# A change to a kernel

A Trainium2 kernel in raw Bass for eight cores. Each change is traced through the code before it is run; then its result is given, and at the end why.

## The inputs

From the reference program:

~~~python
D_MODEL = 1024
BATCH = 16
SEQ = 2048
DEPTH = 1
HEAD_DIM = 64
HEADS_PER_GROUP = 8
DILATED_GROUPS = ((128, 1), (512, 4), (2048, 16))
N_ATTN_HEADS = HEADS_PER_GROUP * len(DILATED_GROUPS)
ATTN_QKV_WIDTH = N_ATTN_HEADS * HEAD_DIM
ATTN_OUT_WIDTH = HEADS_PER_GROUP * HEAD_DIM
N_FOURIER_GROUPS = 4
FOURIER_GROUP_DIM = 128
FOURIER_WIDTH = N_FOURIER_GROUPS * FOURIER_GROUP_DIM
D_FF = 4 * D_MODEL
NUM_BUCKETS = 32
REL_MAX_DISTANCE = 1024
Q_OFF = 0
K_OFF = Q_OFF + ATTN_QKV_WIDTH
V_OFF = K_OFF + ATTN_QKV_WIDTH
F_OFF = V_OFF + ATTN_QKV_WIDTH
GA_OFF = F_OFF + FOURIER_WIDTH
GF_OFF = GA_OFF + D_MODEL
IN_WIDTH = GF_OFF + D_MODEL
DEEPNORM_ALPHA = (2 * DEPTH) ** 0.25
DEEPNORM_BETA = (8 * DEPTH) ** -0.25
LN_EPS = 1e-5
NEG_INF = -1e30
def setup_inputs(seed: int = 0) -> dict:
    key = jax.random.key(seed)
    ks = jax.random.split(key, 16)
    f32 = jnp.float32
    nrm = lambda k, shape, scale: jax.random.normal(k, shape, f32) * scale
    return {
        "x": nrm(ks[0], (BATCH, SEQ, D_MODEL), 1.0),
        "rel_bias": nrm(ks[1], (NUM_BUCKETS, N_ATTN_HEADS), 0.1),
        "w_in": nrm(ks[2], (DEPTH, D_MODEL, IN_WIDTH), D_MODEL ** -0.5),
        "w_fourier_out": nrm(ks[3], (DEPTH, FOURIER_WIDTH, D_MODEL), DEEPNORM_BETA * FOURIER_WIDTH ** -0.5),
        "w_attn_out": nrm(ks[4], (DEPTH, ATTN_OUT_WIDTH, D_MODEL), DEEPNORM_BETA * ATTN_OUT_WIDTH ** -0.5),
        "w_out": nrm(ks[5], (DEPTH, D_MODEL, D_MODEL), DEEPNORM_BETA * D_MODEL ** -0.5),
        "ln1_g": 1.0 + nrm(ks[6], (DEPTH, D_MODEL), 0.02),
        "ln1_b": nrm(ks[7], (DEPTH, D_MODEL), 0.02),
        "w_up": nrm(ks[8], (DEPTH, D_MODEL, D_FF), D_MODEL ** -0.5),
        "b_up": nrm(ks[9], (DEPTH, D_FF), 0.02),
        "w_down": nrm(ks[10], (DEPTH, D_FF, D_MODEL), DEEPNORM_BETA * D_FF ** -0.5),
        "b_down": nrm(ks[11], (DEPTH, D_MODEL), 0.02),
        "ln2_g": 1.0 + nrm(ks[12], (DEPTH, D_MODEL), 0.02),
        "ln2_b": nrm(ks[13], (DEPTH, D_MODEL), 0.02),
    }
~~~

## The kernel

This version passes the check below. Parts that the changes do not touch are left out, as marked.

~~~python
import numpy as np
import ml_dtypes
import concourse.bass as bass
import concourse.mybir as mybir
from concourse.bass_utils import run_bass_kernel_spmd
F32 = mybir.dt.float32
BF16 = mybir.dt.bfloat16
AF = mybir.ActivationFunctionType
ALU = mybir.AluOpType
NCORES = 8
S = 2048
D = 1024
NSEQ = 2
DFF = 4096
ALPHA = 2.0 ** 0.25
EPS = 1e-5
NEG = -30000.0
GROUPS = ((128, 1), (512, 4), (2048, 16))
POOL_BYTES = 206 * 1024
TABW = 16 * 512 + 8 * 128
class Res:
    __slots__ = ("name", "writers", "readers", "inherit", "excl")
    def __init__(self, name, inherit=(), excl=False):
        self.name = name
        self.excl = excl
        self.writers = []
        self.readers = []
        self.inherit = list(inherit)
class Op:
    __slots__ = ("eng", "fn", "deps", "dma", "sem", "val", "signal", "idx")
class KB:
    ENGS = ("pe", "act", "dve", "pool", "sp")
    def __init__(self, nc):
        self.nc = nc
        self.ops = {e: [] for e in self.ENGS}
        self.n = 0
        self.ndma = 0
        self.NDMASEM = 16
        self.nsw = 0
        self.dma_last = [None] * self.NDMASEM
        self.dma_cnt = [0] * self.NDMASEM
        self.out_dmas = []
    def op(self, eng, fn, reads=(), writes=(), dma=False, is_out=False):
        o = Op()
        o.eng, o.fn, o.dma, o.signal, o.idx = eng, fn, dma, False, self.n
        self.n += 1
        deps = []
        for r in reads:
            deps += r.inherit
            deps += r.writers
            if r.excl:
                deps += [q for q in r.readers if q.eng != eng]
        for r in writes:
            deps += r.inherit
            deps += r.writers
            deps += r.readers
        if dma and eng == "pool":
            o.sem, o.val = ("sw", self.nsw), 16
            self.nsw += 1
            o.signal = True
        elif dma:
            j = self.ndma % self.NDMASEM
            self.ndma += 1
            if self.dma_last[j] is not None:
                deps.append(self.dma_last[j])
            self.dma_cnt[j] += 1
            o.sem, o.val = j, 16 * self.dma_cnt[j]
            self.dma_last[j] = o
            o.signal = True
        else:
            o.sem, o.val = None, None
        seen = set()
        o.deps = []
        for d in deps:
            if d.idx in seen or d is o:
                continue
            seen.add(d.idx)
            if d.eng == "pe" and eng == "pe" and not d.dma:
                continue
            o.deps.append(d)
            d.signal = True
        for r in reads:
            r.readers.append(o)
        for r in writes:
            r.writers = [o]
            r.readers = []
            r.inherit = []
        self.ops[eng].append(o)
        if is_out:
            self.out_dmas.append(o)
        return o
    def emit(self):
        nc = self.nc
        esem = {e: nc.alloc_semaphore("s_" + e) for e in self.ENGS}
        dsem = {j: nc.alloc_semaphore("d_%d" % j) for j in range(self.NDMASEM)}
        for j in range(self.nsw):
            dsem[("sw", j)] = nc.alloc_semaphore("w_%d" % j)
# ... lines 98 to 106 left out
        def run(e, eng):
            waited = {}
            for o in self.ops[e]:
                for d in o.deps:
                    if d.dma:
                        key, sem, val = ("d", d.sem), dsem[d.sem], d.val
                    else:
                        key, sem, val = ("e", d.eng), esem[d.eng], d.val
                    if waited.get(key, 0) >= val:
# ... lines 116 to 128 left out
            def _(eng):
                run("sp", eng)
            @block.scalar
            def _(eng):
                run("act", eng)
            @block.vector
            def _(eng):
                run("dve", eng)
            @block.gpsimd
            def _(eng):
                run("pool", eng)
            @block.tensor
            def _(eng):
                run("pe", eng)
class Mem:
    def __init__(self, nc):
        self.pool = nc.alloc_sbuf_tensor("pool", [128, POOL_BYTES // 4], F32)
        self.regions = []
        self.top = 0
        self.htop = POOL_BYTES
        self.marks = []
    def mark(self):
        self.marks.append((self.top, len(self.regions)))
    def release(self):
        top, n = self.marks.pop()
        for i in range(n, len(self.regions)):
            self.regions[i][3] = False
        self.top = top
    def alloc(self, name, nbytes, nres=1, high=False):
        nbytes = (nbytes + 31) // 32 * 32
        if high:
            self.htop -= nbytes
            start = self.htop
        else:
            start = self.top
            self.top += nbytes
        assert self.top <= self.htop, (name, self.top, self.htop, nbytes)
        inherit = []
        for (s, e, rs, alive) in self.regions:
            if (not alive) and s < start + nbytes and start < e:
                for r in rs:
                    inherit += r.writers + r.readers + r.inherit
        rs = [Res("%s_%d" % (name, i), inherit) for i in range(nres)]
        self.regions.append([start, start + nbytes, rs, True])
        return start, rs
    def reuse(self, name, start, nbytes, nres=1):
        inherit = []
        for reg in self.regions:
            if reg[0] < start + nbytes and start < reg[1]:
                reg[3] = False
                for r in reg[2]:
                    inherit += r.writers + r.readers + r.inherit
        rs = [Res("%s_%d" % (name, i), inherit) for i in range(nres)]
        self.regions.append([start, start + nbytes, rs, True])
        return rs
    def add_late(self, ops, start, end):
        for (s, e, rs, alive) in self.regions:
            if alive and s < end and start < e:
                for r in rs:
                    r.inherit += ops
    def view(self, off, dtype, shape, parts=128, p0=0):
        n = 1
        for s_ in shape:
            n *= s_
        assert off % 4 == 0
        if dtype == F32:
            ap = self.pool[p0:p0 + parts, off // 4: off // 4 + n]
        else:
            assert n % 2 == 0
            ap = self.pool[p0:p0 + parts, off // 4: off // 4 + n // 2].bitcast(BF16)
        if len(shape) == 1:
            return ap
        names = ["a%d" % i for i in range(len(shape))]
        pat = "p (%s) -> p %s" % (" ".join(names), " ".join(names))
        kw = {names[i]: shape[i] for i in range(1, len(shape))}
        return ap.rearrange(pat, **kw)
def t5_buckets(rel):
    half = 16
    ret = np.where(rel > 0, half, 0)
    n = np.abs(rel)
    max_exact = half // 2
    n_f = np.maximum(n, 1).astype(np.float32)
    large = max_exact + (np.log(n_f / max_exact) / np.log(1024 / max_exact) * (half - max_exact)).astype(np.int32)
    large = np.minimum(large, half - 1)
    return (ret + np.where(n < max_exact, n, large)).astype(np.int32)
def build(debug=None, nseq=NSEQ):
    nc = bass.Bass("TRN2", target_bir_lowering=False)
    kb = KB(nc)
    mem = Mem(nc)
    def din(name, shape, dt=F32):
        return nc.dram_tensor(name, list(shape), dt, kind="ExternalInput").ap()
    x_d = din("x", [NSEQ, S, D])
    wqk_d = din("wqk", [12, 2, 128, 8, 128])
    wv_d = din("wv", [3, 128, 8, 512])
    wf_d = din("wf", [128, 8, 512])
    wg_d = din("wg", [16, 128, 8, 128])
    wao_d = din("wao", [128, 4, D])
# ... lines 226 to 238 left out
    out_d = nc.dram_tensor("out", [NSEQ, S, D], F32, kind="ExternalOutput").ap()
    dbg_d = None
    if debug is not None:
        dbg_d = nc.dram_tensor("dbg", list(debug[1]), debug[2], kind="ExternalOutput").ap()
    banks = [nc.alloc_psum_tensor("bank%d" % i, [128, 512], F32) for i in range(8)]
    bres = [Res("bank%d" % i, excl=True) for i in range(8)]
    bank_free = list(range(8))
    def next_bank():
        i = bank_free.pop(0)
        return banks[i], bres[i]
    def bfree(br):
        i = bres.index(br)
        assert i not in bank_free
        bank_free.append(i)
    def palloc(name, dtype, shape, parts=128, nres=1, high=False):
        n = 1
        for s_ in shape:
            n *= s_
        off, rs = mem.alloc(name, n * (4 if dtype == F32 else 2), nres, high)
        return mem.view(off, dtype, shape, parts), rs, off
    identf, identf_r, _ = palloc("identf", F32, [128])
    identb, identb_r, _ = palloc("identb", BF16, [128])
    onesf, onesf_r, _ = palloc("onesf", F32, [64])
    ccsc, ccsc_r, _ = palloc("ccsc", BF16, [256])
    pvec, pvec_r, _ = palloc("pvec", F32, [72])
    g2b, g2b_r, _ = palloc("g2b", F32, [D])
    b2b, b2b_r, _ = palloc("b2b", F32, [D])
    mhalf, mhalf_r, _ = palloc("mhalf", F32, [8])
    def dma(eng, out, in_, reads=(), writes=(), is_out=False):
        return kb.op(eng, lambda e: e.dma_start(out=out, in_=in_), reads, writes, dma=True, is_out=is_out)
    dma("sp", identf, identf_d, writes=identf_r)
    dma("sp", identb, identb_d, writes=identb_r)
# ... lines 271 to 280 left out
    def evac_copy(out, in_, reads, writes, scale=None, eng=None):
        if eng is None:
            eng = ("act", "dve")[evac_rr[0] % 2]
            evac_rr[0] += 1
        if eng == "act":
            if scale is None:
                return kb.op("act", lambda e: e.activation(out=out, in_=in_, func=AF.Copy), reads, writes)
            return kb.op("act", lambda e: e.activation(out=out, in_=in_, func=AF.Copy, scale=scale), reads, writes)
        if scale is None:
            return kb.op("dve", lambda e: e.tensor_copy(out=out, in_=in_), reads, writes)
        return kb.op("dve", lambda e: e.tensor_scalar(out=out, in0=in_, scalar1=scale, scalar2=None, op0=ALU.mult),
                     reads, writes)
    def mm(out, lhsT, rhs, start, stop, reads, writes, skip=False):
        if skip:
            return kb.op("pe", lambda e: e.matmul(out, lhsT, rhs, start=start, stop=stop, skip_group_check=True),
                         reads, writes)
        return kb.op("pe", lambda e: e.matmul(out, lhsT, rhs, start=start, stop=stop), reads, writes)
    def tr(out, in_, reads, writes):
        return kb.op("pe", lambda e: e.transpose(out, in_, identf), list(reads) + identf_r, writes)
    class Ring:
        def __init__(self, n, nbuf, load):
            self.n, self.nbuf, self.load, self.nxt = n, nbuf, load, 0
        def need(self, k):
            lim = min(self.n - 1, k + self.nbuf - 1)
            while self.nxt <= lim:
                self.load(self.nxt, self.nxt % self.nbuf)
                self.nxt += 1
    wout_s = nc.dram_tensor("wout_s", [128, 8 * D], BF16).ap()
    wup_s = nc.dram_tensor("wup_s", [8, 128, 8 * 512], BF16).ap()
    wdn_s = nc.dram_tensor("wdn_s", [8, 128, 32 * 128], BF16).ap()
    wout_sr = [Res("wout_s")]
    wup_sr = [Res("wup_s%d" % i) for i in range(8)]
    wdn_sr = [Res("wdn_s%d" % i) for i in range(8)]
    cast_jobs = [(wup_s[i], wup_d[i].rearrange("p c n -> p (c n)"), [wup_sr[i]]) for i in range(8)]
    cast_jobs.insert(2, (wout_s, wout_d.rearrange("p c n -> p (c n)"), wout_sr))
    cast_jobs += [(wdn_s[i], wdn_d[i].rearrange("p c n -> p (c n)"), [wdn_sr[i]]) for i in range(8)]
    def emit_scratch_casts(n):
        for _ in range(n):
            if cast_jobs:
                o_, i_, r_ = cast_jobs.pop(0)
                dma("pool", o_, i_, writes=r_)
    den_s = nc.dram_tensor("den_s", [1, 2 * S], F32).ap()
    rden_s = nc.dram_tensor("rden_s", [1, 2 * S], F32).ap()
    den_sr = [Res("den_s")]
    rden_sr = [Res("rden_s")]
    class _Stop(Exception):
        pass
    def finish_debug(ap, rs):
        dma("sp", dbg_d, ap, reads=rs, is_out=True)
        raise _Stop()
    late_stores = []
    try:
        for s in range(nseq):
            mem.mark()
            mem.mark()
            xT, xT_r, _ = palloc("xT", BF16, [8, S], nres=16)
            attnT, attnT_r, _ = palloc("attnT", BF16, [4, S], nres=4)
            xs, xs_r, _ = palloc("xs", F32, [3, D], nres=3, high=True)
            xs_ring = Ring(16, 3, lambda k, b: dma("sp", xs[:, b, :], x_d[s, k * 128:(k + 1) * 128, :],
                                                   writes=[xs_r[b]]))
            xs_ring.need(0)
            if late_stores:
                n0 = kb.n
                for fn_ in late_stores[0]:
                    fn_()
                late_ops = [o for o in kb.ops["sp"] if o.idx >= n0]
                mem.add_late(late_ops, late_stores[1], late_stores[2])
                late_stores.clear()
            mem.mark()
            wv, wv_r, wv_off = palloc("wv", BF16, [2, 8, 512], nres=2)
            wf = mem.view(wv_off, BF16, [8, 512])
            wf_r = []
            mem.mark()
            tab, tab_r, _ = palloc("tab", BF16, [TABW])
            V, V_r, _ = palloc("V", BF16, [3, 16, 8, 65], nres=3)
            Vm = V.rearrange("p g c h e -> p (g c h) e")[:, :, 64:65]
            kb.op("dve", (lambda Vm: lambda e: e.memset(Vm, 1.0))(Vm), writes=V_r)
            wqk, wqk_r, _ = palloc("wqk", BF16, [2, 2, 8, 128], nres=2)
            pair_order = [4 * g + pp for pp in range(4) for g in range(3)]
            def load_wqk(k, b):
                dma("pool", wqk[:, b], wqk_d[pair_order[k]].rearrange("a p c n -> p a c n"), writes=[wqk_r[b]])
            wqk_ring = Ring(12, 2, load_wqk)
            wv_ring = Ring(3, 2, lambda k, b: dma("pool", wv[:, b], wv_d[k], writes=[wv_r[b]]))
            dma("pool", wv[:, 0], wv_d[0], writes=[wv_r[0]])
            wv_ring.nxt = 1
            dma("pool", wqk[:, 0], wqk_d[pair_order[0]].rearrange("a p c n -> p a c n"), writes=[wqk_r[0]])
            wqk_ring.nxt = 1
            dma("pool", tab, tab_d, writes=tab_r)
            wv_ring.need(0)
            wqk_ring.need(0)
            late = []
            def v_chunk(g, d, nkc, c):
                for _ in v_chunk_steps(g, d, nkc, c, None):
                    pass
            def v_chunk_steps(g, d, nkc, c, eng):
                seg, kc = c // nkc, c % nkc
                t0 = (128 * kc) * d + seg
                bk, br = next_bank()
                for dc in range(8):
                    if d == 1:
                        lhsT = xT[:, dc, t0:t0 + 128]
                    else:
                        lhsT = xT[:, dc, t0:t0 + 127 * d + 1:d]
                    mm(bk[:, :], lhsT, wv[:, g % 2, dc, :], dc == 0, dc == 7, xT_r + [wv_r[g % 2]], [br])
                    if dc == 7:
                        def ev(bk=bk, br=br):
                            evac_copy(V[:, g, c, :, 0:64], bk[:, :].rearrange("p (h e) -> p h e", h=8), [br],
                                      [V_r[g]], eng=eng)
                            bfree(br)
                        if eng is None:
                            ev()
                        else:
                            late.append(ev)
                    yield
            for tt in range(16):
                xs_ring.need(tt)
                b = tt % 3
                for half in range(2):
                    bk, br = next_bank()
                    for j in range(4):
                        dc = half * 4 + j
                        tr(bk[:, j * 128:(j + 1) * 128], xs[:, b, dc * 128:(dc + 1) * 128], [xs_r[b]], [br])
                    evac_copy(xT[:, half * 4:half * 4 + 4, tt * 128:(tt + 1) * 128],
                              bk[:, :].rearrange("p (j t) -> p j t", j=4), [br], [xT_r[tt]])
                    bfree(br)
                if tt >= 1:
                    v_chunk(0, 1, 16, tt - 1)
            v_chunk(0, 1, 16, 15)
            if debug is not None and debug[0] == "xT" and s == 0:
                finish_debug(xT, xT_r)
            kb.op("act", lambda e: e.activation(out=tab, in_=tab, func=AF.Exp), tab_r, tab_r)
            for reg in mem.regions:
                if reg[0] >= mem.htop:
                    reg[3] = False
            mem.htop = POOL_BYTES
            acc, acc_r, _ = palloc("acc", F32, [2, S], parts=65, nres=2)
            qk, qk_r, _ = palloc("qk", BF16, [2, 2, S], nres=4)
            PT, PT_r, _ = palloc("PT", BF16, [4, 512], nres=4)
            rd, rd_r, _ = palloc("rd", F32, [32])
            rbc, rbc_r, _ = palloc("rbc", F32, [2, S], parts=64)
            def norm_dma():
                dma("sp", den_s, acc[64:65, :, :].rearrange("o e t -> o (e t)"), reads=acc_r, writes=den_sr)
                dma("sp", rd, den_s.rearrange("o (p j) -> (o p) j", j=32), reads=den_sr, writes=rd_r)
                kb.op("dve", lambda e: e.reciprocal(out=rd, in_=rd), rd_r, rd_r)
                dma("sp", rden_s.rearrange("o (p j) -> (o p) j", j=32), rd, reads=rd_r, writes=rden_sr)
                dma("sp", rbc.rearrange("p e t -> p (e t)"), rden_s.to_broadcast([64, 2 * S]), reads=rden_sr, writes=rbc_r)
            def norm_mul(pp_):
                for e2 in range(2):
                    for tq in range(4):
                        cs = slice(tq * 512, (tq + 1) * 512)
                        kb.op("dve", (lambda cs, e2: lambda e: e.tensor_tensor(
                            out=attnT[64 * e2:64 * e2 + 64, pp_, cs], in0=acc[0:64, e2, cs], in1=rbc[:, e2, cs],
                            op=ALU.mult))(cs, e2), [acc_r[e2]] + rbc_r, [attnT_r[pp_]])
            pt_cnt = [0]
            pending_norm = None
            pairs = [(pp, g) for pp in range(4) for g in range(3)]
            def proj_steps(k, eng=None):
                d = GROUPS[pairs[k][1]][1]
                wb = k % 2
                wqk_ring.need(k)
                for which in range(2):
                    for tq in range(4):
                        bk, br = next_bank()
                        for dc in range(8):
                            mm(bk[:, :], wqk[:, wb, which, dc, :], xT[:, dc, tq * 512:(tq + 1) * 512],
                               dc == 0, dc == 7, xT_r + [wqk_r[wb]], [br])
                            if dc == 7:
                                dst = qk[:, wb, which, :].rearrange("p (r l) -> p r l", r=d)[
                                    :, :, tq * 512 // d:(tq + 1) * 512 // d]
                                src = bk[:, :].rearrange("p (m r) -> p r m", r=d)
                                def ev(dst=dst, src=src, bk=bk, br=br, which=which):
                                    evac_copy(dst, src, [br], [qk_r[wb * 2 + which]],
                                              scale=(0.125 if which == 0 else None), eng=eng)
                                    bfree(br)
                                if eng is None:
                                    ev()
                                else:
                                    late.append(ev)
                            yield
            def v_steps(g, eng=None):
                d = GROUPS[g][1]
                wv_ring.need(g)
                for c in range(16):
                    for _ in v_chunk_steps(g, d, S // d // 128, c, eng):
                        yield
            def dense_for(k):
                if k < 2:
                    for _ in v_steps(k + 1, "act"):
                        yield
                if k + 1 < len(pairs):
                    for _ in proj_steps(k + 1, "act"):
                        yield
            NDENSE = [192, 192] + [64] * 9 + [0]
            for _ in proj_steps(0):
                pass
            for pair_i, (pp, g) in enumerate(pairs):
                if True:
                    win, d = GROUPS[g]
                    L = S // d
                    nkc = L // 128
                    wb = pair_i % 2
                    def make_head(e2, g=g, d=d, L=L, nkc=nkc, pp=pp, wb=wb):
                        hg = 2 * pp + e2
                        h = 8 * g + hg
                        b0 = 64 * e2
                        qT = qk[b0:b0 + 64, wb, 0, :]
                        kT = qk[b0:b0 + 64, wb, 1, :]
                        qkres = [qk_r[wb * 2], qk_r[wb * 2 + 1]]
                        visits = []
                        for c in range(16):
# ... lines 491 to 493 left out
                            if d == 16:
                                bank_i, bcol = c // 4, 128 * (c % 4)
                            else:
                                bank_i, bcol = c // 2, 256 * (c % 2) + j0
                            visits.append((c, seg * L + qa, qb - qa, j0, bank_i, bcol))
# ... lines 499 to 501 left out
                        def emit_qk(bi):
                            bk, br = next_bank()
                            sbanks[bi] = (bk, br)
                            first = True
                            for (c, q0, w, j0, bank_i, bcol) in visits:
                                if bank_i != bi:
                                    continue
                                mm(bk[:, bcol:bcol + w], kT[:, c * 128:(c + 1) * 128], qT[:, q0:q0 + w],
                                   first, False, qkres, [br], skip=True)
                                first = False
                        def emit_exp(bi, pb):
                            bk, br = sbanks.pop(bi)
                            vs = [v for v in visits if v[4] == bi]
                            c0 = min(v[5] for v in vs)
                            c1 = max(v[5] + v[2] for v in vs)
                            kb.op("act", lambda e: e.activation(out=PT[:, pb, c0:c1], in_=bk[:, c0:c1], func=AF.Exp),
                                  [br], [PT_r[pb]])
                            bfree(br)
                            if d == 16:
                                pv = PT[:, pb, :].rearrange("p (a b) -> p a b", a=4)
                                tcols = tab[:, 8192 + 128 * hg:8192 + 128 * hg + 128].unsqueeze(1).to_broadcast(
                                    [128, 4, 128])
                            else:
                                pv = PT[:, pb, c0:c1]
                                tcols = tab[:, 512 * h + c0:512 * h + c1]
                            kb.op("dve", lambda e: e.tensor_tensor(out=pv, in0=pv, in1=tcols, op=ALU.mult),
                                  [PT_r[pb]] + tab_r, [PT_r[pb]])
                        def emit_pv(bi, pb, pend):
                            vs = [v for v in visits if v[4] == bi]
                            for (c, q0, w, j0, bank_i, bcol) in vs:
                                pos = q0
                                while pos < q0 + w:
                                    ot = pos // 512
                                    end = min(q0 + w, (ot + 1) * 512)
                                    if ot not in otile:
                                        otile[ot] = next_bank() + (True,)
                                    ob, obr, first = otile[ot]
                                    otile[ot] = (ob, obr, False)
                                    mm(ob[0:65, pos - ot * 512:end - ot * 512], V[:, g, c, hg, :],
                                       PT[:, pb, bcol + pos - q0:bcol + end - q0],
                                       first, False, [V_r[g], PT_r[pb]], [obr], skip=True)
                                    pos = end
                            nxt = [v for v in visits if v[4] > bi]
                            lim = nxt[0][1] if nxt else S
                            for ot in sorted(otile):
                                if (ot + 1) * 512 <= lim:
                                    ob, obr, _f = otile.pop(ot)
                                    def merge(ot=ot, ob=ob, obr=obr):
                                        if g == 0:
                                            av = acc[:, e2, ot * 512:(ot + 1) * 512]
                                            kb.op("dve", lambda e: e.tensor_copy(out=av, in_=ob[0:65, :]),
                                                  [obr], [acc_r[e2]])
                                        elif g == 1:
                                            av = acc[:, e2, ot:S:4]
                                            kb.op("dve", lambda e: e.tensor_tensor(out=av, in0=ob[0:65, :], in1=av, op=ALU.add),
                                                  [obr, acc_r[e2]], [acc_r[e2]])
                                        else:
                                            av = acc[:, e2, :].rearrange("p (n r) -> p r n", r=16)[:, 4 * ot:4 * ot + 4, :]
                                            src = ob[0:65, :].rearrange("p (j n) -> p j n", j=4)
                                            kb.op("dve", lambda e: e.tensor_tensor(out=av, in0=src, in1=av, op=ALU.add),
                                                  [obr, acc_r[e2]], [acc_r[e2]])
                                        bfree(obr)
                                    pend.append(merge)
                            if not nxt:
                                assert not otile
                        return nb, emit_qk, emit_exp, emit_pv
                    heads = [make_head(0), make_head(1)]
                    items = [(hd, bi) for hd in heads for bi in range(hd[0])]
                    LA = 2
                    for it in items[:LA]:
                        it[0][1](it[1])
                    dense = dense_for(pair_i)
                    per = NDENSE[pair_i] // len(items)
                    if pair_i >= 1:
                        emit_scratch_casts(1)
                    if pending_norm is not None:
                        norm_mul(pending_norm)
                        pending_norm = None
                    pend = []
                    last = None
                    for ii, it in enumerate(items):
                        pb = pt_cnt[0] % 4
                        pt_cnt[0] += 1
                        it[0][2](it[1], pb)
                        for fn in late:
                            fn()
                        late.clear()
                        for mfn in pend:
                            mfn()
                        pend = []
                        if ii + LA < len(items):
                            nx = items[ii + LA]
                            nx[0][1](nx[1])
                        for _ in range(per):
                            next(dense, None)
                        if last is not None:
                            last[0][0][3](last[0][1], last[1], pend)
                        last = (it, pb)
                    for _ in dense:
                        pass
                    for fn in late:
                        fn()
                    late.clear()
                    last[0][0][3](last[0][1], last[1], pend)
                    for mfn in pend:
                        mfn()
                    if pair_i == 1:
                        wf_r.extend(mem.reuse("wf", wv_off, 8 * 512 * 2))
                        dma("pool", wf, wf_d, writes=wf_r)
                if g == 2:
                    norm_dma()
                    pending_norm = pp
            norm_mul(pending_norm)
            emit_scratch_casts(2)
            mem.release()
            if debug is not None and debug[0] == "attnT" and s == 0:
                finish_debug(attnT, attnT_r)
            reft, reft_r, _ = palloc("reft", BF16, [4, S], nres=4)
            wao, wao_r, _ = palloc("wao", BF16, [4, D])
            wfo, wfo_r, _ = palloc("wfo", BF16, [4, D])
            dma("pool", wao, wao_d, writes=wao_r)
            dma("pool", wfo, wfo_d, writes=wfo_r)
            mem.mark()
            UT, UT_r, _ = palloc("UT", BF16, [4, S], nres=16)
            UTe, UTe_r, _ = palloc("UTe", BF16, [4, S // 2])
            UTo, UTo_r, _ = palloc("UTo", BF16, [4, S // 2])
            AB, AB_r, _ = palloc("AB", BF16, [8, 4, 256], nres=1)
            a1024, a1024_r, _ = palloc("a1024", BF16, [4, 128], parts=1)
            c1024, c1024_r, _ = palloc("c1024", BF16, [S], parts=1)
            dftb, dftb_r, _ = palloc("dftb", BF16, [2, 8, 512], nres=2)
            dma("sp", c1024, c1024_d, writes=c1024_r)
            dft_ring = Ring(8, 2, lambda k, b: dma("sp", dftb[:, b], dft_d[k // 2, k % 2], writes=[dftb_r[b]]))
            dft_ring.need(0)
            for gq in range(4):
                for tq in range(4):
                    bk, br = next_bank()
                    for dc in range(8):
                        mm(bk[:, :], wf[:, dc, gq * 128:(gq + 1) * 128], xT[:, dc, tq * 512:(tq + 1) * 512],
                           dc == 0, dc == 7, xT_r + wf_r, [br])
                    evac_copy(UT[:, gq, tq * 512:(tq + 1) * 512], bk[:, :], [br], [UT_r[gq * 4 + tq]], eng="act")
                    bfree(br)
            H = S // 2
            kb.op("dve", lambda e: e.tensor_tensor(out=UTe[:, :, 1:H], in0=UT[:, :, 1:H], in1=UT[:, :, S - 1:H:-1],
                                                   op=ALU.add), UT_r, UTe_r)
            kb.op("dve", lambda e: e.tensor_copy(out=UTe[:, :, 0:1], in_=UT[:, :, 0:1]), UT_r, UTe_r)
            kb.op("dve", lambda e: e.tensor_tensor(out=UTo[:, :, 1:H], in0=UT[:, :, 1:H], in1=UT[:, :, S - 1:H:-1],
                                                   op=ALU.subtract), UT_r, UTo_r)
            kb.op("dve", lambda e: e.memset(UTo[:, :, 0:1], 0.0), (), UTo_r)
            bk, br = next_bank()
            for gq in range(4):
                mm(bk[0:1, gq * 128:(gq + 1) * 128], UT[:, gq, H:H + 1], ccsc[:, 0:128], True, True,
                   UT_r + ccsc_r, [br], skip=True)
            evac_copy(a1024, bk[0:1, :].rearrange("p (g n) -> p g n", g=4), [br], a1024_r, eng="act")
            bfree(br)
            for c in range(8):
                for gp in range(2):
                    bk, br = next_bank()
                    for j in range(2):
                        gq = gp * 2 + j
                        mm(bk[:, j * 256:j * 256 + 128], UTe[:, gq, c * 128:(c + 1) * 128], ccsc[:, 0:128], True, True,
                           UTe_r + ccsc_r, [br], skip=True)
                        mm(bk[:, j * 256 + 128:(j + 1) * 256], UTo[:, gq, c * 128:(c + 1) * 128], ccsc[:, 128:256],
                           True, True, UTo_r + ccsc_r, [br], skip=True)
                    evac_copy(AB[:, c, gp * 2:gp * 2 + 2, :], bk[:, :].rearrange("p (j n) -> p j n", j=2), [br], AB_r)
                    bfree(br)
            li = 0
            for kt in range(4):
                fb = [next_bank() for _ in range(4)]
                for cs_ in range(2):
# ... lines 671 to 673 left out
                    for c in range(8):
                        for gq in range(4):
                            mm(fb[gq][0][:, :], AB[:, c, gq, cs_ * 128:(cs_ + 1) * 128], dftb[:, b, c, :],
                               cs_ == 0 and c == 0, False, AB_r + [dftb_r[b]], [fb[gq][1]])
                for gq in range(4):
                    mm(fb[gq][0][:, :], a1024[0:1, gq, :], c1024[0:1, kt * 512:(kt + 1) * 512], False, True,
                       a1024_r + c1024_r, [fb[gq][1]])
                for gq in range(4):
                    evac_copy(reft[:, gq, kt * 512:(kt + 1) * 512], fb[gq][0][:, :], [fb[gq][1]], [reft_r[gq]])
                    bfree(fb[gq][1])
            mem.release()
            emit_scratch_casts(20)
            if debug is not None and debug[0] == "reft" and s == 0:
                finish_debug(reft, reft_r)
            mergedT, mergedT_r, mergedT_off = palloc("mergedT", BF16, [8, S], nres=8, high=True)
            wout, wout_r, _ = palloc("wout", BF16, [8, D], high=True)
            wup, wup_r, _ = palloc("wup", BF16, [2, 8, 512], nres=2, high=True)
            dma("sp", wout, wout_s, reads=wout_sr, writes=wout_r)
            wup_ring = Ring(32, 2, lambda k, b: dma("sp", wup[:, b], wup_s[k % 8], reads=[wup_sr[k % 8]],
                                                    writes=[wup_r[b]]))
            wup_ring.need(0)
            mem.mark()
            wg, wg_r, _ = palloc("wg", BF16, [4, 8, 128], nres=4)
            gts, gts_r, _ = palloc("gts", BF16, [2, 2, 512], nres=4)
# ... lines 698 to 701 left out
            for dc in range(8):
                wg_ring.need(dc)
                wslots = [2 * (dc % 2), 2 * (dc % 2) + 1]
                for tq in range(4):
# ... lines 706 to 732 left out
                    kb.op("dve", (lambda gbuf, dc, cs: lambda e: e.tensor_tensor(
                        out=mergedT[:, dc, cs], in0=t12[:, gbuf, 0, :], in1=t12[:, gbuf, 1, :], op=ALU.add))(gbuf, dc, cs),
                        [t12_r[gbuf * 2], t12_r[gbuf * 2 + 1]], [mergedT_r[dc]])
            mem.release()
            mem.release()
            mem.release()
            if debug is not None and debug[0] == "mergedT" and s == 0:
                finish_debug(mergedT, mergedT_r)
            mem.mark()
            xr, xr_r, _ = palloc("xr", F32, [3, D], nres=3)
            z1, z1_r, _ = palloc("z1", F32, [2, D], nres=2)
# ... lines 744 to 798 left out
            def ln1_tr(tq, sub, zb):
                ab = tq % 2
                for half in range(2):
# ... lines 802 to 805 left out
                    for j in range(4):
                        dc = half * 4 + j
                        for (dst, dst_r, so, bo) in ((h1T[:, dc, sub * 128:(sub + 1) * 128], h1T_r[dc], G1, B1),
                                                     (ah1T[:, ab, dc, sub * 128:(sub + 1) * 128], ah1T_r[ab * 8 + dc], AG1, AB1)):
                            if half == 0:
                                kb.op("act", (lambda bk, j, dc, dst, so, bo: lambda e: e.activation(
# ... lines 812 to 814 left out
                                    [br] + pvec_r, [dst_r])
                            else:
                                kb.op("dve", (lambda bk, j, dc, dst, so, bo: lambda e: e.tensor_scalar(
                                    out=dst, in0=bk[:, j * 128:(j + 1) * 128],
# ... lines 819 to 822 left out
            def ln2(tq):
                for sub in range(4):
                    ln2_sub(tq, sub)
            def ln2_sub(tq, sub):
                ab = tq % 2
                if True:
                    tt = tq * 4 + sub
                    tok = slice(tt * 128, (tt + 1) * 128)
# ... lines 831 to 859 left out
                    kb.op("pool", lambda e: e.tensor_tensor(
                        out=zn2[:, zb, 512:1024], in0=zn2[:, zb, 512:1024], in1=b2b[:, 512:1024], op=ALU.add),
                        [zn2_r[zb]] + b2b_r, [zn2_r[zb]])
                    stores.append((lambda dst, srcap, rs: lambda: dma("sp", dst, srcap, reads=rs, is_out=True))(
                        out_d[s, tok, :], zn2[:, zb, :], [zn2_r[zb]]))
            def up_fg(tq, fg):
# ... lines 866 to 881 left out
            def down_dc(tq, dc):
                ab = tq % 2
                k = tq * 8 + dc
                wdn_ring.need(k)
                db = k % 2
                bk, br = next_bank()
                for fc in range(32):
                    mm(bk[:, :], wdn[:, db, fc, :], hidT[:, fc, :], fc == 0, fc == 31, hidT_r + [wdn_r[db]], [br])
                kb.op("dve", (lambda bk, dc, ab: lambda e: e.scalar_tensor_tensor(
                    out=ah1T[:, ab, dc, :], in0=bk[:, :], scalar=pvec[:, BDN + dc:BDN + dc + 1], in1=ah1T[:, ab, dc, :],
                    op0=ALU.add, op1=ALU.add))(bk, dc, ab), [br, ah1T_r[ab * 8 + dc]] + pvec_r, [ah1T_r[ab * 8 + dc]])
                bfree(br)
            pend = None
            for sub in range(4):
                zb = ln1_mix(0, sub)
                if pend is not None:
                    ln1_tr(0, pend[0], pend[1])
                pend = (sub, zb)
            ln1_tr(0, pend[0], pend[1])
            if debug is not None and debug[0] == "h1T":
                finish_debug(h1T, h1T_r)
            for tq in range(4):
                for fg in range(8):
                    up_fg(tq, fg)
                    if tq > 0 and 2 <= fg < 6:
                        stores.pop(0)()
                    if tq > 0 and fg < 4:
                        ln2_sub(tq - 1, fg)
                zbs = {}
# ... lines 911 to 921 left out
            if s + 1 < nseq:
                late_stores.extend([list(stores), zn2_off, zn2_off + 3 * D * 4])
                stores = []
            while stores:
                stores.pop(0)()
            mem.release()
            mem.release()
            for reg in mem.regions:
                if reg[0] >= mem.htop:
                    reg[3] = False
            mem.htop = POOL_BYTES
    except _Stop:
        pass
    kb.emit()
    return nc
def host_inputs(x, rel_bias, w_in, w_fourier_out, w_attn_out, w_out, ln1_g, ln1_b, w_up, b_up, w_down, b_down,
# ... lines 938 to 940 left out
    Q, K_, V_, F_, GA, GF = 0, 1536, 3072, 4608, 5120, 6144
    def tile_w(w):
        return np.ascontiguousarray(w.reshape(8, 128, -1).transpose(1, 0, 2))
    wqk = np.stack([np.stack([tile_w(w_in[:, Q + 128 * p:Q + 128 * (p + 1)]),
                              tile_w(w_in[:, K_ + 128 * p:K_ + 128 * (p + 1)])]) for p in range(12)])
    wv = np.stack([tile_w(w_in[:, V_ + 512 * g:V_ + 512 * (g + 1)]) for g in range(3)])
    wf = tile_w(w_in[:, F_:F_ + 512])
    wg = np.stack([tile_w(w_in[:, GA + 128 * i:GA + 128 * (i + 1)]) for i in range(16)])
    wao = np.ascontiguousarray(np.asarray(w_attn_out, f32)[0].reshape(4, 128, D).transpose(1, 0, 2))
# ... lines 950 to 962 left out
    for g, (win, d) in enumerate(GROUPS):
        bk = t5_buckets(rel * d)
        for hh in range(8):
# ... lines 966 to 969 left out
            else:
                tab[:, 512 * h:512 * h + 512] = np.tile(t_, (1, 2))
# ... lines 972 to 981 left out
    identb = np.eye(128).astype(ml_dtypes.bfloat16)
    def pp(v):
        return np.asarray(v, f32).reshape(-1, 128).T
    g1, b1 = np.asarray(ln1_g, f32)[0], np.asarray(ln1_b, f32)[0]
    pvec_parts = [pp(g1), pp(b1), None, None, pp(np.asarray(b_down, f32)[0]), pp(np.asarray(b_up, f32)[0])]
    shared = dict(wqk=wqk, wv=wv, wf=wf, wg=wg, wao=wao, wfo=wfo, wout=wout, wup=wup, wdn=wdn, tab=tab, dft=dft,
                  ccsc=ccsc, c1024=c1024, identf=identf, identb=identb,
                  g2b=np.ascontiguousarray(np.broadcast_to(np.asarray(ln2_g, f32)[0], (128, D))),
                  b2b=np.ascontiguousarray(np.broadcast_to(np.asarray(ln2_b, f32)[0], (128, D))))
    return shared, pvec_parts
_CACHE = {}
def kernel(x, rel_bias, w_in, w_fourier_out, w_attn_out, w_out, ln1_g, ln1_b, w_up, b_up, w_down, b_down,
# ... lines 994 to 1009 left out
    res = run_bass_kernel_spmd(nc, in_maps, core_ids=list(range(_ncores)))
    if _debug is not None:
        return res.results
    return np.concatenate([r["out"] for r in res.results], axis=0)
~~~

## The check

Each version is built for the chip and then run in the instruction-level simulator with its race detector on. The run must end, and the outputs must be finite and agree with the reference within bounds. A version can fail by a data race, a semaphore race, a deadlock, NaN or inf, wrong values, a read of memory that it has not written, or a refusal by the build. The simulator fills memory that was never written with NaN and refuses most reads of bytes that still belong to an earlier tile.

## Change 1, to the kernel above

~~~diff
--- before.py
+++ after.py
@@ -16,7 +16,7 @@
 EPS = 1e-5
 NEG = -30000.0
 GROUPS = ((128, 1), (512, 4), (2048, 16))
-POOL_BYTES = 206 * 1024
+POOL_BYTES = 207 * 1024 + 768
 TABW = 16 * 512 + 8 * 128
 class Res:
     __slots__ = ("name", "writers", "readers", "inherit", "excl")
@@ -348,8 +348,6 @@
                 late_stores.clear()
             mem.mark()
             wv, wv_r, wv_off = palloc("wv", BF16, [2, 8, 512], nres=2)
-            wf = mem.view(wv_off, BF16, [8, 512])
-            wf_r = []
             mem.mark()
             tab, tab_r, _ = palloc("tab", BF16, [TABW])
             V, V_r, _ = palloc("V", BF16, [3, 16, 8, 65], nres=3)
@@ -413,18 +411,24 @@
                 if reg[0] >= mem.htop:
                     reg[3] = False
             mem.htop = POOL_BYTES
-            acc, acc_r, _ = palloc("acc", F32, [2, S], parts=65, nres=2)
-            qk, qk_r, _ = palloc("qk", BF16, [2, 2, S], nres=4)
-            PT, PT_r, _ = palloc("PT", BF16, [4, 512], nres=4)
+            acc0, acc0_r, _ = palloc("acc", F32, [2, S], parts=65, nres=2)
+            acc1 = mem.view(wv_off, F32, [2, S], parts=65)
+            acc1_r = []
+            accs = [(acc0, acc0_r), (acc1, acc1_r)]
+            qk, qk_r, qk_off = palloc("qk", BF16, [2, 2, S], nres=4)
+            wf, wf_r, _ = palloc("wf", BF16, [8, 512], high=True)
+            PT, PT_r, _ = palloc("PT", BF16, [3, 512], nres=3)
             rd, rd_r, _ = palloc("rd", F32, [32])
             rbc, rbc_r, _ = palloc("rbc", F32, [2, S], parts=64)
-            def norm_dma():
+            def norm_dma(pp_):
+                acc, acc_r = accs[pp_ % 2]
                 dma("sp", den_s, acc[64:65, :, :].rearrange("o e t -> o (e t)"), reads=acc_r, writes=den_sr)
                 dma("sp", rd, den_s.rearrange("o (p j) -> (o p) j", j=32), reads=den_sr, writes=rd_r)
                 kb.op("dve", lambda e: e.reciprocal(out=rd, in_=rd), rd_r, rd_r)
                 dma("sp", rden_s.rearrange("o (p j) -> (o p) j", j=32), rd, reads=rd_r, writes=rden_sr)
                 dma("sp", rbc.rearrange("p e t -> p (e t)"), rden_s.to_broadcast([64, 2 * S]), reads=rden_sr, writes=rbc_r)
             def norm_mul(pp_):
+                acc, acc_r = accs[pp_ % 2]
                 for e2 in range(2):
                     for tq in range(4):
                         cs = slice(tq * 512, (tq + 1) * 512)
@@ -547,6 +551,7 @@
                                 if (ot + 1) * 512 <= lim:
                                     ob, obr, _f = otile.pop(ot)
                                     def merge(ot=ot, ob=ob, obr=obr):
+                                        acc, acc_r = accs[pp % 2]
                                         if g == 0:
                                             av = acc[:, e2, ot * 512:(ot + 1) * 512]
                                             kb.op("dve", lambda e: e.tensor_copy(out=av, in_=ob[0:65, :]),
@@ -574,13 +579,10 @@
                     per = NDENSE[pair_i] // len(items)
                     if pair_i >= 1:
                         emit_scratch_casts(1)
-                    if pending_norm is not None:
-                        norm_mul(pending_norm)
-                        pending_norm = None
                     pend = []
                     last = None
                     for ii, it in enumerate(items):
-                        pb = pt_cnt[0] % 4
+                        pb = pt_cnt[0] % 3
                         pt_cnt[0] += 1
                         it[0][2](it[1], pb)
                         for fn in late:
@@ -589,6 +591,9 @@
                         for mfn in pend:
                             mfn()
                         pend = []
+                        if ii == (10 if g == 0 else 4) and pending_norm is not None:
+                            norm_mul(pending_norm)
+                            pending_norm = None
                         if ii + LA < len(items):
                             nx = items[ii + LA]
                             nx[0][1](nx[1])
@@ -605,11 +610,12 @@
                     last[0][0][3](last[0][1], last[1], pend)
                     for mfn in pend:
                         mfn()
-                    if pair_i == 1:
-                        wf_r.extend(mem.reuse("wf", wv_off, 8 * 512 * 2))
+                    if pair_i == 2:
+                        acc1_r.extend(mem.reuse("acc1", wv_off, 2 * S * 4, nres=2))
+                    if pair_i == 8:
                         dma("pool", wf, wf_d, writes=wf_r)
                 if g == 2:
-                    norm_dma()
+                    norm_dma(pp)
                     pending_norm = pp
             norm_mul(pending_norm)
             emit_scratch_casts(2)
~~~

### Trace

**Step 1. The hunks.**
- `POOL_BYTES` goes from 210944 to 212736 bytes.
- `wf`, `wf_r` over the `wv` bytes are removed.
- `acc` becomes `acc0`. `acc1` is a view at `wv_off`, with an empty list `acc1_r`, and both sit in `accs`.
- `wf` becomes a high allocation, and `PT` goes from 4 slots to 3.
- `norm_dma`, `norm_mul` and `merge` pick `accs[pp % 2]`.
- `norm_mul` moves from the pair start to item 10 (g 0) or 4 (otherwise).
- `pb` is taken modulo 3.
- `mem.reuse` of the `wv` bytes moves to pair 2 and serves `acc1`. The `wf` DMA moves to pair 8.

**Step 2. Attention-phase bytes.** Printed constants: 512+256+256+512+288+4096+4096+32 = 10048. `xT` 32768 gives 42816, and `attnT` 16384 gives 59200. `xs` high takes 12288, from 200448. `wv` 16384 spans 59200 to 75584. `tab` 18432 ends at 94016, `V` 49920 at 143936, `wqk` 8192 at 152128.

After `mem.htop = POOL_BYTES`: `acc` ends at 168512, `qk` at 184896, and `wf` takes 8192 high, so htop = 204544. `PT` 3072 ends at 187968, `rd` 128 at 188096, `rbc` 16384 at 204480. The assert holds with 64 bytes left. Lines 271 to 280 are left out, so another constant there is not countable.

**Step 3. Does the tensor fit the chip?** The Trainium skill (SBUF) gives 224 KiB per partition less 16 KiB of descriptor scratch, about 208 KiB = 212992. The pool takes 212736, leaving at most 256 bytes. No other SBUF allocation is printed.

**Step 4. Later phases against the lower high mark.** `wf` keeps its 8192 bytes until the end of the sequence.
- Fourier: top 75584, `reft` 91968, `wao` 100160, `wfo` 108352, `UT` 124736, `UTe` 132928, `UTo` 141120, `AB` 157504, `a1024` 158528, `c1024` 162624, `dftb` 179008, under 204544.
- `mergedT`, `wout`, `wup` high: 171776, 155392, 139008.
- Gate phase: `wg` ends at 116544 and `gts` at 120640. `t12` is not printed; 18368 bytes remain.
- LN/FFN phase: top 10048, `xr` 22336, `z1` 30528, then lines 744 to 798 are left out. Its ceiling fell from 145408 to 139008, a loss of 6400. The total cannot be formed, so this remains an open risk and not a finding.

**Step 5. Is `wf` safe in its new place?** Its bytes, 204544 to 212736, held `xs`. The loop `if reg[0] >= mem.htop: reg[3] = False` marks `xs` dead first, so `alloc` gives `wf_r` the `xs` loads and transposes as `inherit`. The pair 8 DMA waits on them and fills all [8,512].

`mem.release()` after attention marks the `wf` region dead, since its index lies past the mark. Could a new tile land there? htop stays 204544, so `mergedT` ends exactly at 204544 and every low tile stays below. In the second sequence `xs`, 200448 to 212736, overlaps the dead `wf` and dead `mergedT` and inherits their readers. The Fourier matmuls read with `xT_r + wf_r`, a list now filled by `palloc`.

**Step 6. `acc1` over `wv`.** Who last reads `wv`? `wv_ring.need(0)` loads 0 and 1; `need(1)` in pair 0 loads 2 into slot 0; `need(2)` loads nothing. `v_steps(2)` belongs to pair 1 and is drained by the end of that pair. At the end of pair 2 `mem.reuse("acc1", wv_off, 2 * S * 4, nres=2)` covers 16384 bytes, exactly `wv`, and collects its DMAs and matmul readers into both resources. The first `acc1` write is a pair 3 merge (pp 1), with `[acc_r[e2]]` in writes, so it waits for the PE readers.

`accs` holds the list object that `extend` fills, so `acc_r[e2]` exists by then. Pairs 0 to 2 use only index 0. The second sequence makes a fresh list and reuses again at its own pair 2.

After the release top is 75584, so `reft` begins above `acc1`. Later tiles over 59200 to 75584 inherit from the dead `acc1` region, the final `norm_mul` reads included.

**Step 7. Accumulator content.** For pp 1, g 0 copies `ob[0:65, :]` into all four 512-column tiles of each e2 before g 1 adds. Partition 64, read by `norm_dma`, is therefore written. pp 2 rewrites `acc0`: its writers list picks up `norm_dma(0)` and `norm_mul(0)` as readers. pp 3 rewrites `acc1` after `norm_mul(1)`, emitted in pair 6.

Closures: `merge` sees `pp` through the `make_head` default. `av` is local to each call, and `acc` inside `norm_mul` is local too.

**Step 8. Is the delayed `norm_mul` always reached?** `pending_norm` is set after pairs 2, 5 and 8; pairs 3, 6 and 9 have g 0. There `bank_i = c // 2` gives banks 0 to 7 per head, 16 items, so ii 10 occurs. pp 3 is handled by the call after the loop.

Could `rbc` be overwritten early? `norm_dma(1)` comes after pair 5 and `norm_mul(0)` in pair 3; `writes=rbc_r` waits on those readers.

The removed call at the pair start protected single `acc` from the next g 0 copy. Between it and item 10, merges now touch only the other buffer. Its DVE neighbours are table multiplies, before it and after it. All its operands carry resources, and the filter drops only PE-to-PE dependencies. The multiply's two SBUF inputs both start at partition 0, as a safe VectorE pair should.

**Step 9. `PT` with three slots.** Item 0 writes slot 0. Item 1 writes slot 1, then PV reads slot 0. Item 2 writes slot 2 and reads 1. Item 3 writes slot 0, whose PV matmuls were emitted in item 1 and are in `PT_r[0].readers`. The last PV of a pair is emitted before the next pair begins, and the running `pt_cnt` keeps the rotation. A middle item 10 in pair 0 uses slot 1 and waits on item 7's PV. No index reaches 3.

**Step 10. Deadlock and banks.** Every dependency points to an operation emitted earlier, and each engine runs its list in emission order, so no cycle arises. The moved operations take no PSUM bank; `next_bank` and `bfree` order is unchanged. Pool DMAs keep their number, each with its own semaphore. The waiting code in `run` and `emit` is partly left out and untouched.

**Step 11. Weighing.** The riskiest new access is the `acc1` merge over the `wv` bytes. It is closed by `acc1_r.extend(mem.reuse("acc1", wv_off, 2 * S * 4, nres=2))`, after the last `wv` matmul and before pair 3. The remaining doubt is space: 64 bytes in attention, at most 256 in SBUF, and the unprinted LN/FFN total under a ceiling 6400 bytes lower. No printed line shows an overflow. The forecast is a pass, with a build refusal for space as the likeliest alternative.

Verdict before the run: it passes the check (chance of passing: 79 in 100).

### Result

The version passed the check.

## Why change 1 passed

A near version failed with a data race:

~~~text
RaceCondition: Single-core race (core 0)
WRITE(pool) without proper synchronization with prior op READ(pool) which is PE instruction #2121, but this WRITE is only synchronized with PE instructions through #2096. The current op is SDMA packets on HWDGE queue of SP (qSPDynamicHW) engines 0,1,2,3,4,5,6,7,8,9,10,11,12,13,14,15 (#39 on engine 0).
Prior Instruction I-20308 :  PE Matmult out=[dt.float32@bank3_set:[[512, 128], [1, 512]]] in=[dt.bfloat16@pool_set+6560:[[105472, 128], [1, 512]], dt.bfloat16@pool_set+84256:[[105472, 128], [1, 128]]] start_tensor_calc=True stop_tensor_calc=False tile_size=(128, 128) tile_position=(0, 0)  update:S[s_pe]++1
[cut]
~~~

From that version to this one:

~~~diff
--- before.py
+++ after.py
@@ -17,5 +17,5 @@
 NEG = -30000.0
 GROUPS = ((128, 1), (512, 4), (2048, 16))
-POOL_BYTES = 206 * 1024
+POOL_BYTES = 207 * 1024 + 768
 TABW = 16 * 512 + 8 * 128
 class Res:
@@ -417,7 +417,6 @@
             accs = [(acc0, acc0_r), (acc1, acc1_r)]
             qk, qk_r, qk_off = palloc("qk", BF16, [2, 2, S], nres=4)
-            wf = mem.view(qk_off, BF16, [8, 512])
-            wf_r = []
-            PT, PT_r, _ = palloc("PT", BF16, [4, 512], nres=4)
+            wf, wf_r, _ = palloc("wf", BF16, [8, 512], high=True)
+            PT, PT_r, _ = palloc("PT", BF16, [3, 512], nres=3)
             rd, rd_r, _ = palloc("rd", F32, [32])
             rbc, rbc_r, _ = palloc("rbc", F32, [2, S], parts=64)
@@ -584,5 +583,5 @@
                     last = None
                     for ii, it in enumerate(items):
-                        pb = pt_cnt[0] % 4
+                        pb = pt_cnt[0] % 3
                         pt_cnt[0] += 1
                         it[0][2](it[1], pb)
@@ -614,6 +613,5 @@
                     if pair_i == 2:
                         acc1_r.extend(mem.reuse("acc1", wv_off, 2 * S * 4, nres=2))
-                    if pair_i == 10:
-                        wf_r.extend(mem.reuse("wf", qk_off, 8 * 512 * 2))
+                    if pair_i == 8:
                         dma("pool", wf, wf_d, writes=wf_r)
                 if g == 2:
~~~

The place most likely to break is `wf`, read by the Fourier matmuls after `mem.release()` has marked it dead.

In the near version `wf` lay at `qk_off`. The message's `pool_set+84256` in bf16 elements is byte 168512, which is that offset, and `+6560` is `xT[:, 0, 1536:2048]`. The prior read is thus a `wf` projection matmul (dc 0, gq 0, tq 3). `dftb` spans 162624 to 179008 and covers it. `palloc` copied only dependencies that existed at allocation, and `dft_ring.need(0)` emitted its SP loads before any `wf` matmul. Hence "only synchronized with PE instructions through #2096" against #2121. The write is likely the load of slot 0 (162624 to 170816).

`palloc("wf", BF16, [8, 512], high=True)` puts `wf` at 204544 to 212736. `mem.htop` stays 204544 through the Fourier phase and only falls from there until the sequence ends, and the assert keeps low tiles beneath it. The old base kept `wf` in the `wv` region, below the mark popped after attention. Room comes from the larger `POOL_BYTES` and three `PT` slots: four would reach 205504. The rule, that inheritance sees only earlier operations, comes from `alloc` and `op`.

The trace in hindsight. The forecast was right. Steps 4 and 5 decided it: `dftb` ends at 179008 and "htop stays 204544", so nothing is placed over `wf` before its matmuls. One detail of step 6 is false: `wv_ring.need(0)` loads only slot 1, since slot 0 is filled by the explicit `dma("pool", wv[:, 0], wv_d[0], writes=[wv_r[0]])` and `wv_ring.nxt = 1` follows it. The conclusion about the last reader of `wv` does not depend on it. Step 11 named the `acc1` merge as riskiest, while the run that failed broke on the placement of `wf`; the line cited for `acc1` does close that access.

The pass settles the space doubts of steps 2 to 4 and 11, among them the LN/FFN total that rested on left-out lines. The message's offsets also agree with `xT` at 10048 and `qk` at 168512, so the constants before them were fully counted. Step 8's 16 items lean partly on unprinted `nb` lines. Chip behaviour was not run.

To carry over. When a buffer moves inside a mark/release allocator, check whether it is still read after its release, and whether a tile placed over it is allocated, or gets its first load emitted, before those reads; the dependencies that `alloc` copies at allocation cannot include later readers.
